# A change to a kernel

A Trainium2 kernel in raw Bass. Each change is traced through the code before it is run; then its result is given, and at the end why.

## The inputs

From the reference program:

~~~python
D_MODEL = 1024
BATCH = 1
SEQ = 1024
DEPTH = 1
SB_HEADS = 8
SB_HEAD_DIM = 64
SB_WIDTH = SB_HEADS * SB_HEAD_DIM
Q_BLOCK = 128
ML_HEADS = 4
ML_HEAD_DIM = 128
ML_WIDTH = ML_HEADS * ML_HEAD_DIM
ML_CHUNK = 64
CONV_WIDTH = 4
N_BRANCH = 2
SPLIT_SIZES = (SB_WIDTH, SB_WIDTH, SB_WIDTH, SB_WIDTH,
               ML_WIDTH, ML_WIDTH, ML_WIDTH, ML_WIDTH, ML_WIDTH,
               ML_HEADS, ML_HEADS, D_MODEL, D_MODEL)
IN_COLS = 4 * SB_WIDTH + 5 * ML_WIDTH + 2 * ML_HEADS + N_BRANCH * D_MODEL
F_GATE_OFFSET = 4 * SB_WIDTH + 5 * ML_WIDTH + ML_HEADS
DEEPNORM_ALPHA = (2.0 * DEPTH) ** 0.25
DEEPNORM_BETA = (8.0 * DEPTH) ** -0.25
LN_EPS = 1e-5
kernel_name = "hybrid_stickbreak_mlstm_deepnorm_adaln"
_drawn_inputs = setup_inputs
def setup_inputs(seed: int = 0) -> dict:
    key = jax.random.key(seed)
    ks = jax.random.split(key, 14)
    D = D_MODEL
    nrm = lambda k, shape: jax.random.normal(k, shape, jnp.float32)
    x = nrm(ks[0], (BATCH, SEQ, D))
    c = nrm(ks[1], (BATCH, D))
    w_ada = nrm(ks[2], (DEPTH, D, 3 * D)) * (0.1 * D ** -0.5)
    b_ada = 0.01 * nrm(ks[3], (DEPTH, 3 * D))
    w_in = nrm(ks[4], (DEPTH, D, IN_COLS)) * D ** -0.5
    b_in = 0.02 * nrm(ks[5], (DEPTH, IN_COLS))
    b_in = b_in.at[:, F_GATE_OFFSET:F_GATE_OFFSET + ML_HEADS].add(
        jnp.linspace(3.0, 6.0, ML_HEADS, dtype=jnp.float32))
    conv_w = nrm(ks[6], (DEPTH, CONV_WIDTH, 2 * ML_WIDTH)) * CONV_WIDTH ** -0.5
    conv_b = 0.02 * nrm(ks[7], (DEPTH, 2 * ML_WIDTH))
    ml_norm_g = 1.0 + 0.02 * nrm(ks[8], (DEPTH, ML_WIDTH))
    w_sb_proj = nrm(ks[9], (DEPTH, SB_WIDTH, D)) * (SB_WIDTH ** -0.5 * DEEPNORM_BETA)
    w_ml_proj = nrm(ks[10], (DEPTH, ML_WIDTH, D)) * (ML_WIDTH ** -0.5 * DEEPNORM_BETA)
    w_out = nrm(ks[11], (DEPTH, D, D)) * (D ** -0.5 * DEEPNORM_BETA)
    ln_g = 1.0 + 0.02 * nrm(ks[12], (DEPTH, D))
    ln_b = 0.02 * nrm(ks[13], (DEPTH, D))
    return {"x": x, "c": c, "w_ada": w_ada, "b_ada": b_ada, "w_in": w_in, "b_in": b_in,
            "conv_w": conv_w, "conv_b": conv_b, "ml_norm_g": ml_norm_g,
            "w_sb_proj": w_sb_proj, "w_ml_proj": w_ml_proj, "w_out": w_out,
            "ln_g": ln_g, "ln_b": ln_b}
def setup_inputs(seed=0):
    import zlib
    import numpy as np
    out = dict(_drawn_inputs(seed))
    spreads = {}
    factors = {'b_ada': 8.0, 'conv_b': 8.0, 'ml_norm_g': 8.0, 'ln_g': 2.89, 'ln_b': 2.747}
    for name, (base, spread) in spreads.items():
        noise = np.random.default_rng([zlib.crc32(name.encode()), seed]).standard_normal(out[name].shape)
        drawn = base * np.exp(spread * noise) if base else spread * noise
        out[name] = __import__('jax').numpy.asarray(drawn.astype(out[name].dtype))
    for name, factor in factors.items():
        out[name] = (out[name] * factor).astype(out[name].dtype)
    return out
~~~

## The kernel

This version passes the check below. Parts that the changes do not touch are left out, as marked.

~~~python
from contextlib import ExitStack
import concourse.bass as bass
from concourse import mybir
ALU = mybir.AluOpType
ACT = mybir.ActivationFunctionType
F32 = mybir.dt.float32
F32R = mybir.dt.float32r
P = 128
D = 1024
S = 1024
KT = D // P
HALF = 512
# ... lines 13 to 15 left out
NC = S // P
# ... lines 17 to 36 left out
JOB_MM = 3 * KT * 2
PRO_JOBS = 5
JOBS = ["mlk", "mlq", "mlv", "mlo", "mlz", "sbq", "sbk", "sbv", "sbz"]
JOBS_LAST = JOBS[:5] + ["gml0", "gsb0", "gsb1", "gsb2"]
NJ = len(JOBS)
# ... lines 42 to 52 left out
SLOTS = [(tb, part) for tb in range(NC) for part in range(1 if tb < 4 else 2)]
NS = len(SLOTS)
def keys(s):
# ... lines 56 to 58 left out
    return (0, HALF) if part else (HALF, (tb + 1) * P)
def n_keys(s):
    lo, hi = keys(s)
    return hi - lo
def diagonal(s):
    return SLOTS[s][1] == 0
def continues(s):
    return SLOTS[s][1] == 1
def closes(s):
    return s + 1 == NS or not continues(s + 1)
def caps(s):
    return sum(2 if diagonal(x) and n_keys(x) > P else 1 for x in range(s))
NCAP = caps(NS)
PRE = 48
PRO_K = 3
# ... lines 74 to 92 stand in the diff
             (JOB_MM * 5 + 4, 2, "z_cap", 0, 0), (JOB_MM * 5 + 20, 2, "z_log", 0, 0),
             (JOB_MM * 5 + 32, 2, "z_sum", 0, 0), (JOB_MM * 6 + 1, 2, "z_exp", 0, 0),
             (JOB_MM * 6 + 12, 2, "z_mul", 0, 0)]
    for j in range(n):
        found += [(JOB_MM * j + 24, 0, "evac", j, 0), (JOB_MM * (j + 1), 0, "evac", j, 1)]
    for c in range(2, 2 * n + 2):
        j, odd = divmod(c - 3, 2)
        found.append((JOB_MM * j + 36 + 12 * odd, 1, "split", c, 0))
    return [e[2:] for e in sorted(found) if lo < e[0] <= hi]
# ... lines 102 to 117 left out
def build_kernel(nc, x, c, w_ada, b_ada, w_in, b_in, conv_w, conv_b, ml_norm_g, w_sb_proj, w_ml_proj, w_out,
# ... lines 119 to 130 left out
    with ExitStack() as ctx:
# ... lines 132 to 135 left out
        bank = [ctx.enter_context(nc.psum_tensor(f"bank{n}", [P, HALF], F32)) for n in range(8)]
        proj_ps, z_ps, y_ps, misc_ps = bank[0:2], bank[2:4], bank[4], bank[5:8]
# ... lines 138 to 146 left out
        ident = sb("ident", [P, P])
# ... lines 148 to 154 left out
        earlier = lt("earlier", [P, P])
        barred = lt("barred", [P, P])
        sel_all = lt("sel_all", [P, NH, P])
        tok = lt("tok", [P, NC, 4, NH])
        dec = lt("dec", [P, NC, NH])
        bm = lt("bm", [P, S])
        sig = lt("sig", [P, S])
        inner = ExitStack()
        it = lambda name, shape, dt=F32: sb(name, shape, dt, inner)
        qH, qL = it("qH", [P, S], F32R), it("qL", [P, S], F32R)
        kH, kL = it("kH", [P, S], F32R), it("kL", [P, S], F32R)
        v_tok = it("v_tok", [P, NC, P])
# ... lines 167 to 173 stand in the diff
        m_vraw = it("m_vraw", [P, S])
        m_gate = it("m_gate", [P, S])
        m_ktok = it("m_ktok", [P, NC, P])
        m_vtok = it("m_vtok", [P, NC, P + 1])
        m_num = it("m_num", [P, NC, P + 1])
        m_w = it("m_w", [P, NC, P])
        m_state = it("m_state", [P, P + 1])
        m_s = it("m_s", [P, P])
        m_tmp = it("m_tmp", [P, P + 1])
        h_tok = it("h_tok", [P, 4, NC])
        h_dec = it("h_dec", [P, NC])
        h_col = it("h_col", [P, 56])
        stat = it("stat", [P, NC, 6])
        mv = it("mv", [P, NC, 2])
# ... lines 188 to 207 left out
        after = ExitStack()
        at = lambda name, shape, dt=F32: sb(name, shape, dt, after)
# ... lines 210 to 239 left out
        m_filled = [sem(f"misc_filled{n}") for n in range(2)]
        m_drained = [sem(f"misc_drained{n}") for n in range(2)]
        bm_made, bm_out, bm_in = sem("bm_made"), sem("bm_out"), sem("bm_in")
        dec_filled, dec_drained = sem("dec_filled"), sem("dec_drained")
# ... lines 244 to 247 left out
        z_done, ex_done, ez_capped = two("z_done"), two("ex_done"), two("ez_capped")
        ln_done, rem_done = two("ln_done"), two("rem_done")
        scan_done, a_done = two("scan_done"), two("a_done")
        at_filled, at_out, pv_done = two("at_filled"), two("at_out"), two("pv_done")
        y_staged, y_stored = sem("y_staged"), sem("y_stored")
        pair_split, h_cols = sem("pair_split"), sem("h_cols_done")
        conv_acc, conv_done, conv_pad = sem("conv_acc"), sem("conv_done"), sem("conv_pad")
        conv_exp, conv_cap, conv_log, conv_sig = sem("conv_exp"), sem("conv_cap"), sem("conv_log"), sem("conv_sig")
        w_sum, w_exp = sem("w_sum"), sem("w_exp")
# ... lines 257 to 273 left out
        pro_ps = [[y_ps[0:2 * NH, :], misc_ps[2][0:2 * NH, :]],
                  [proj_ps[half][:] for half in range(2)], [z_ps[half][:] for half in range(2)]]
        ada_ps = misc_ps[0]
        gate_ps = [y_ps, misc_ps[2]]
        out_ps = [proj_ps, misc_ps[0:2], z_ps]
        F_V, F_MK, F_MV, F_CHUNK, F_HN = 0, 1, 2, 3, 19
        def m_count(n, i, k):
            return i * M_PER[n] + (M_PRO[n] + k)
        def job(i, j):
# ... lines 283 to 288 stand in the diff
            return sigm if n == 0 or n > KT else yT[:, n - 1]
        wo_buffer = [raw[:, n // 2, (n % 2) * HALF:(n % 2 + 1) * HALF] for n in range(4)] + [
            w_raw[:, merge_slot(KT - 1, q)].rearrange("p k c -> p (k c)") for q in (1, 2, 3)]
        def conv_buffer(k):
            return (m_num[:, :, 0:P], sig[:].rearrange("p (c t) -> p c t", t=P))[k]
        def halves(h):
            return slice(h * HALF, (h + 1) * HALF)
# ... lines 296 to 301 left out
        def _(sp):
# ... lines 303 to 307 left out
            for row, src in rows:
                src = src.rearrange("(t p) -> t p", p=P)
                sp.dma_start(prm[row:row + src.shape[0], :], src).then_inc(params_in, 16)
# ... lines 311 to 395 left out
        def _(pool):
# ... lines 397 to 455 left out
        def _(pe):
# ... lines 457 to 462 left out
            def project(i, lo, hi, base_job=None, other_banks=0):
                for n in range(lo, hi):
                    j, r = divmod(n, JOB_MM)
                    half, r = divmod(r, JOB_MM // 2)
                    k, term = divmod(r, 3)
                    number = job(i, j) if base_job is None else base_job + j
                    first = chunk(i, 2 * j) if base_job is None else 2 * (base_job + j)
                    slot0 = (2 * PRO_JOBS + 2 * j if base_job is None else first) % 3
                    if half == 0 and term == 0 and k % 4 == 0:
                        pe.wait_ge(wL_done, first + (k // 4 + 1))
                    if r == 0:
                        pe.wait_ge(drained[half], number - other_banks)
                    if r == 0 and number == J_GATES + 1:
                        pe.wait_ge(at_out[half], NH * NS)
                    slot = (slot0 + k // 4) % 3
                    w = (wL if term == 2 else wH)[:, slot, k % 4]
                    a = (hL if term == 1 else hH)[:, k, halves(half)]
                    ins = t.matmul(banks(number)[half][:], w, a, start=(r == 0), stop=(r == JOB_MM // 2 - 1))
                    if r == JOB_MM // 2 - 1:
                        ins.then_inc(filled[half], 1)
                    elif half == 1 and r == 11:
                        ins.then_inc(w_first_used, 1)
            pe.wait_ge(consts, 5)
            pe.wait_ge(params_in, 16 * 7)
            t.transpose(misc_ps[0][:, 0:P], prm[:], ident[:]).then_inc(m_filled[0], 1)
            def ada_columns(d):
                pe.wait_ge(ada_summed, d + 1)
                pe.wait_ge(m_drained[0], d + 1)
                for what in range(2):
                    ins = t.matmul(ada_ps[:, what:what + 1], a_acc[:, d % 2, 0, what], ones[:, 0:1],
                                   start=True, stop=True)
                ins.then_inc(ada_done, 1)
            def turn_x(d):
                pe.wait_ge(x_cols_in[d], 16)
                for n in range(2):
                    if n == 0:
                        pe.wait_ge(mod_done, 2 * d + 2)
                    elif d:
                        pe.wait_ge(m_drained[n], d)
                    for q in range(4):
                        ins = t.transpose(misc_ps[n][:, q * P:(q + 1) * P], x_rows[:, 4 * n + q, d * P:(d + 1) * P],
                                          ident[:])
                    ins.then_inc(m_filled[n], 1)
            def tile_of(k, first, last):
# ... lines 507 to 509 left out
                for n in range(first, last):
                    w = [z[:, PRO_K * (k // 4) + n, k % 4, 0:P if n else 2 * NH] for z in (w_proH, w_proL)]
                    for half in range(2):
                        ins = split_product(pro_ps[n][half], w, (hH[:, k, halves(half)], hL[:, k, halves(half)]),
                                            k, KT)
                        if k == KT - 1:
                            ins.then_inc(filled[half], 1)
            def gate_columns():
                pe.wait_ge(q_exp, 3)
                for n in range(2):
                    pe.wait_ge(m_drained[n], M_PRO[n] - 1)
                    for q in range(4):
                        cc = 4 * n + q
                        ins = t.transpose(misc_ps[n][:, q * P:(q + 1) * P], r_q[:, cc * P:(cc + 1) * P], ident[:])
                    ins.then_inc(m_filled[n], 1)
                for h in range(NH):
                    ins = t.matmul(misc_ps[2][:, h * NC:(h + 1) * NC], sel_all[32:64, h, :],
                                   r_q[32:64, P - 1:S:P], start=True, stop=True)
                ins.then_inc(dec_filled, 1)
# ... lines 529 to 539 left out
            for n in range(PRO_K, PRO_JOBS):
                project(0, 0, JOB_MM, base_job=n, other_banks=1 if n == PRO_K else 0)
            gate_columns()
            def transposes(bank_no, srcs):
                for q, src in enumerate(srcs):
                    ins = t.transpose(misc_ps[bank_no][:, q * P:(q + 1) * P], src, ident[:])
                ins.then_inc(m_filled[bank_no], 1)
            def scores(i, s):
# ... lines 548 to 572 stand in the diff
                lo, hi = keys(s)
                tt = slice((tb % 4) * P, (tb % 4 + 1) * P)
                if SLOTS[s] == (4, 0):
                    pe.wait_ge(y_staged, i * 2 + 1)
                n = (hi - lo) // P
                for b in range(n):
                    j = lo // P + b
                    for h in range(2):
# ... lines 581 to 587 stand in the diff
            def mlstm_first(i, s):
                if s >= 4:
                    cc = s - 4
# ... lines 591 to 597 stand in the diff
                    if cc == 0:
                        pe.wait_ge(state_zero, i + 1)
                    t.matmul(misc_ps[1][:, 0:P + 1], m_ktok[:, cc], m_vtok[:, cc], start=True, stop=True)\
                        .then_inc(m_filled[1], 1)
# ... lines 602 to 609 stand in the diff
            def mlstm_third(i, s):
                if s == 0:
                    for n in range(2):
                        pe.wait_ge(m_drained[n], m_count(n, i, F_V))
                        if n == 0:
                            pe.wait_ge(drained[1], job(i, -2) + 1)
                        transposes(n, [next_v[:, cc * P:(cc + 1) * P] for cc in range(4 * n, 4 * n + 4)])
                if s == 2:
                    for n in range(2):
                        pe.wait_ge(m_drained[n], m_count(n, i, F_MK))
                        if n == 0:
                            pe.wait_ge(conv_done, i * 2 + 1)
                        transposes(n, [m_k[:, cc * P:(cc + 1) * P] for cc in range(4 * n, 4 * n + 4)])
                if s == 3:
                    for n in range(2):
                        pe.wait_ge(m_drained[n], m_count(n, i, F_MV))
                        if n == 0:
# ... lines 627 to 651 stand in the diff
                for n in range(2):
                    pe.wait_ge(hn_done, i * NC + 4 * n + 4)
                    pe.wait_ge(m_drained[n], m_count(n, i, F_HN))
                    transposes(n, [m_num[:, cc, 0:P] for cc in range(4 * n, 4 * n + 4)])
            for i in range(NH):
                iteration(i, i == NH - 1)
            for n in range(J_GATES + 1, J_MERGE):
                project(0, 0, JOB_MM, base_job=n, other_banks=1)
            def merge_tile(m, u, first):
                for r in range(1 if first else 0, 3):
                    kt = NH if r else KT
                    for half in range(2):
                        pe.wait_ge(drained[half], merge_job(m, r) - 1)
                        for k in range(kt):
# ... lines 666 to 672 left out
                            ins = split_product(banks(merge_job(m, r))[half][:],
                                                (wH[:, slot, k % 4], wL[:, slot, k % 4]), [z[:, k, halves(half)] for z in a], k, kt)
                            if r == 0 and half == 1 and k == 3:
                                ins.then_inc(w_first_used, 1)
                        ins.then_inc(filled[half], 1)
# ... lines 678 to 684 left out
            pe.wait_ge(dec_drained, 1)
            for n in range(2):
                t.matmul(gate_ps[n][:], ones[:], g_acc[:, halves(n)], start=True, stop=True).then_inc(gate_filled, 1)
            def out_product(n, half, k):
                y = [z[n % Y_BUFS][:, k] for z in (yH, yL)]
                ins = split_product(out_ps[n % 3][half][:], y, (hH[:, k, halves(half)], hL[:, k, halves(half)]), k, KT)
                if k == KT - 1:
                    ins.then_inc(filled[half], 1)
            for half in range(2):
                pe.wait_ge(drained[half], J_OUT - 1)
                pe.wait_ge(m_drained[half], m_count(half, NH, 0))
# ... lines 696 to 711 left out
        def _(act):
# ... lines 713 to 715 left out
            a.activation(small[:, 0:KT], cols[:, ROW_C:ROW_C + KT], ACT.Exp, scale=-1.0).then_inc(c_exp, 1)
# ... lines 717 to 735 left out
            def shifted(d):
# ... lines 737 to 739 left out
                for n in range(2):
                    act.wait_ge(m_filled[n], d + 2 - n)
                    a.activation(h_raw[:, d % 2, halves(n)], misc_ps[n][:], ACT.Identity, scale=mod[:, 1, d:d + 1],
                                 bias=mod[:, 0, d:d + 1]).then_inc(m_drained[n], 1)
                for n in range(2):
                    act.wait_ge(m_drained[n], d + 2 - n)
                a.activation(hH[:, d], h_raw[:, d % 2], ACT.Copy).then_inc(hH_done, 1)
# ... lines 747 to 766 left out
            for n in range(PRO_JOBS):
# ... lines 768 to 783 left out
                if n == 2:
                    act.wait_ge(rows_in, 16 * 8)
                    a.activation(r_e[:], r_f[:], ACT.Exp, scale=-1.0).then_inc(f_ln, 1)
                    act.wait_ge(f_ln, 1)
                    a.activation(r_e[:], r_e[:], ACT.Ln, bias=1.0).then_inc(f_ln, 1)
                if n == 3:
                    for q in range(1, 4):
                        r = slice(32 * q, 32 * q + 32)
                        act.wait_ge(q_rows, q)
                        a.activation(r_q[r, :], r_q[r, :], ACT.Exp).then_inc(q_exp, 1)
            def odds(i, s):
# ... lines 795 to 802 stand in the diff
                for h in range(2):
                    act.wait_ge(ez_capped[h], i * NCAP + caps(s + 1))
                    if s > 1:
                        act.wait_ge(a_done[h], i * NS + s - 1)
                    a.activation(rem[s % 2][h][:, 0:w], ez[s % 2][h][:, 0:w], ACT.Ln, bias=1.0).then_inc(ln_done[h], 1)
                for h in range(2):
# ... lines 809 to 820 stand in the diff
                act.dma_start(dst[:, halves(tc)], y_stage[:]).then_inc(y_stored, 16)
            def gate_exp(dst, half, number, row):
                act.wait_ge(filled[half], number + 1)
                a.activation(dst[:, halves(half)], banks(number)[half][:], ACT.Exp, bias=ncols[:, row:row + 1],
                             scale=-1.0).then_inc(drained[half], 1)
            def gate_job(m):
# ... lines 827 to 831 left out
            def tasks(i, lo, hi, last):
                for what, n, half in events(lo, hi):
                    if what == "split":
                        cc = n
                        j3, odd = divmod(cc - 3, 2)
# ... lines 837 to 849 left out
                    if what == "z_exp":
                        act.wait_ge(z_sum, i + 1)
                        a.activation(sig[:], sig[:], ACT.Exp, scale=-1.0).then_inc(sig_done, 1)
# ... lines 853 to 856 left out
                    if name[0] == "g":
                        if half == 0:
                            act.wait_ge(pair_split, i * 4 + 4)
                            act.wait_ge(sig_used, i * 2 + 1)
                            act.wait_ge(m_filled[1], m_count(1, i, F_V) + 1)
# ... lines 862 to 871 left out
                    elif name == "mlo":
                        act.wait_ge(filled[half], number + 1)
                        if half == 0:
                            act.wait_ge(m_drained[1], m_count(1, i, 0))
# ... lines 876 to 883 left out
                    else:
                        if half == 0:
                            act.wait_ge(pair_split, i * 4 + 4)
                            if name == "sbv":
                                act.wait_ge(m_filled[1], m_count(1, i, F_V) + 1)
# ... lines 889 to 891 left out
            def conv_exps(i, k):
                act.wait_ge(conv_acc, i * 4 + 2 * k + 2)
                if k:
                    act.wait_ge(sig_used, i * 2 + 1)
                a.activation(conv_buffer(k), by_chunk((m_k, m_q)[k][:]), ACT.Exp, scale=-1.0).then_inc(conv_exp, 1)
            def conv_sigmoid(i, k):
                act.wait_ge(conv_cap, i * 2 + k + 1)
                e = conv_buffer(k)
                a.activation(e, e, ACT.Ln, bias=1.0).then_inc(conv_log, 1)
                act.wait_ge(conv_log, i * 2 + k + 1)
                a.activation(e, e, ACT.Exp, scale=-1.0).then_inc(conv_sig, 1)
            def token_major(i, bank_fill, dst):
                for n in range(2):
# ... lines 905 to 933 stand in the diff
                act.wait_ge(sig_log, i * 2 + 1)
# ... lines 935 to 965 stand in the diff
                    split_high(g % 3, 16 * (g // 3 + 1), (filled[1], J_GATES))
                    act.wait_ge(sig_used, 2 * NH)
                    gate_job(GATE_0)
                for n in range(2):
                    act.wait_ge(m_drained[n], m_count(n, i, F_HN) + 1)
                dst = yml_dram[i] if isinstance(i, int) else yml_dram[bass.ds(i, 1)].rearrange("a p s -> (a p) s")
                act.dma_start(dst, m_w[:].rearrange("p a b -> p (a b)")).then_inc(yml_stored, 16)
            for i in range(NH):
                iteration(i, i == NH - 1)
            def gate_sigmoid(n):
# ... lines 976 to 979 left out
                a.activation(z[:], z[:], ACT.Exp, scale=-1.0).then_inc(g_done, 1)
            def branch_high(n):
                act.wait_ge(y_in[n % 2], 16 * (n // 2 + 1))
                a.activation(ybH[n // NH][:, n % NH], stage[:, n % 2], ACT.Copy).then_inc(yb_H, 1)
# ... lines 984 to 1018 left out
            def w_out_high(lo, hi):
                for n in range(lo, hi):
# ... lines 1021 to 1023 left out
                    a.activation(hH[:, n // 2, halves(n % 2)], wo_buffer[n % 7], ACT.Copy).then_inc(woH_done, 1)
            def y_high_first(n, rows):
                a.activation(yH[n][:, rows], yT[:, rows, n * P:(n + 1) * P], ACT.Copy).then_inc(yH_first, 1)
            def y_high(n):
                if n >= Y_BUFS:
                    act.wait_ge(filled[1], J_OUT + n - Y_BUFS + 1)
                a.activation(yH[n % Y_BUFS][:], yT[:, :, n * P:(n + 1) * P], ACT.Copy).then_inc(yH_done, 1)
# ... lines 1031 to 1056 left out
        def _(dve):
# ... lines 1058 to 1060 left out
            dve.wait_ge(m_filled[0], 1)
            link(v.tensor_copy(cols[:], misc_ps[0][:, 0:P]))
            link(v.tensor_scalar(cols[:, 0:4], cols[:, 0:4], SB_SCALE, None, ALU.mult))
            v.tensor_scalar(ncols[:], cols[:], -1.0, None, ALU.mult).then_inc(m_drained[0], 1)
            dve.wait_ge(m_drained[0], 1)
# ... lines 1066 to 1071 left out
            def ada_rows(d):
# ... lines 1073 to 1075 left out
                for k in range(KT):
                    acc, row = a_acc[:, d % 2, k % 2], a_raw[:, d % A_BUFS, k]
# ... lines 1078 to 1131 left out
            def row_columns():
# ... lines 1133 to 1143 left out
                ends = by(bm[r, :])[:, :, P - 1:P].to_broadcast((32, NC, P))
# ... lines 1145 to 1194 left out
            def split_pair(i):
                dve.wait_ge(drained[1], job(i, -3) + 1)
                for n, (src, hi, lo) in enumerate(((next_k, kH, kL), (next_q, qH, qL))):
                    v.tensor_copy(hi[:], src[:]).then_inc(pair_split, 1)
                    dve.wait_ge(pair_split, i * 4 + (2 * n + 1))
                    v.tensor_tensor(lo[:], src[:], hi[:], ALU.subtract).then_inc(pair_split, 1)
            def cap_odds(i, s):
                w = n_keys(s)
                for h in range(2):
                    e = ez[s % 2][h]
                    dve.wait_ge(ex_done[h], i * NS + s + 1)
# ... lines 1206 to 1212 left out
            def stick_left(i, s):
                w = n_keys(s)
                for h in range(2):
                    r = rem[s % 2][h]
                    dve.wait_ge(rem_done[h], i * NS + s + 1)
                    if continues(s):
                        dve.wait_ge(scan_done[h], i * NS + s)
# ... lines 1220 to 1223 left out
            def gate_y(i, tc):
                for h in range(2):
                    dve.wait_ge(pv_done[h], i * NS + (4 if tc == 0 else NS))
                dve.wait_ge(y_stored, i * 32 + (credit + 16 * tc))
                v.tensor_tensor(y_stage[:], y_ps[:], g_cur[:, halves(tc)], ALU.mult).then_inc(y_staged, 1)
            def tasks(i, lo, hi, last):
                for what, n, half in events(lo, hi):
                    if what == "split":
                        scale = SB_SCALE if (not last and n // 2 < NJ and JOBS[n // 2] == "sbq") else 1.0
                        split_low((2 * PRO_JOBS + n) % 3, chunk(i, n) + 1, scale)
                        continue
                    if what == "o_cap":
                        for h in range(2):
                            dve.wait_ge(drained[h], job(i, 3) + 1)
                        v.tensor_scalar(m_gate[:], m_gate[:], EXP_CAP, None, ALU.min).then_inc(o_capped, 1)
                    elif what == "z_cap":
                        cap_sig(i * 2 + 1)
                    elif what == "z_sum":
                        dve.wait_ge(sig_log, i * 2 + 2)
                        dve.wait_ge(o_log, i + 1)
                        v.tensor_tensor(sig[:], sig[:], m_gate[:], ALU.add).then_inc(z_sum, 1)
                    elif what == "z_mul":
                        dve.wait_ge(drained[1], job(i, 4) + 1)
                        dve.wait_ge(sig_done, i * 2 + 2)
                        v.tensor_tensor(m_gate[:], sig[:], m_vraw[:], ALU.mult).then_inc(sig_used, 1)
                        dve.wait_ge(sig_used, i * 2 + 2)
                        dve.sem_inc(m_gate_done, 1)
# ... lines 1251 to 1253 left out
            def pair_gate(i):
                dve.wait_ge(sig_done, i * 2 + 1)
                v.tensor_tensor(g_cur[:], next_g[:], sig[:], ALU.mult).then_inc(sig_used, 1)
                dve.wait_ge(sig_used, i * 2 + 1)
            def conv_sum(i, k):
                which, half = ("k", "q")[k // 2], k % 2
                dst = (m_k, m_q)[k // 2][:, halves(half)]
                tap = lambda j: h_col[:, H_TAP[which] + j:H_TAP[which] + j + 1]
                src = lambda j: conv_in[:, half * HALF + j:half * HALF + j + HALF]
                dve.wait_ge(drained[half], job(i, k // 2) + 1)
                link(v.tensor_scalar(dst, src(3), tap(3), h_col[:, H_CB[which]:H_CB[which] + 1], ALU.mult, ALU.add))
                for j in (2, 1):
                    link(v.scalar_tensor_tensor(out=dst, in0=src(j), scalar=tap(j), in1=dst, op0=ALU.mult,
                                                op1=ALU.add))
                v.scalar_tensor_tensor(out=dst, in0=src(0), scalar=tap(0), in1=dst, op0=ALU.mult, op1=ALU.add)\
                    .then_inc(conv_acc, 1)
            def conv_bound(i, k):
                dve.wait_ge(conv_exp, i * 2 + k + 1)
                v.tensor_scalar(conv_buffer(k), conv_buffer(k), EXP_CAP, None, ALU.min).then_inc(conv_cap, 1)
            def conv_silu(i, k):
                dst = (m_k, m_q)[k][:].rearrange("p (c t) -> p c t", t=P)
                dve.wait_ge(conv_sig, i * 2 + k + 1)
                v.scalar_tensor_tensor(out=dst, in0=conv_buffer(k), scalar=ML_SCALE if k else 1.0, in1=dst,
                                       op0=ALU.mult, op1=ALU.mult).then_inc(conv_done, 1)
            def chunk_weights(i):
                dve.wait_ge(bm_in, i * 16 + 16)
                u = h_tok[:, 0, :].unsqueeze(2).to_broadcast((P, NC, P))
                link(v.tensor_tensor(m_w[:], m_w[:], u, ALU.add))
                v.scalar_tensor_tensor(out=m_w[:], in0=m_w[:], scalar=0.0,
                                       in1=barred[:].unsqueeze(1).to_broadcast((P, NC, P)),
                                       op0=ALU.min, op1=ALU.add).then_inc(w_sum, 1)
            def weighted_keys(i):
                for n in range(2):
                    dve.wait_ge(m_filled[n], m_count(n, i, F_MK) + 1)
                    w = h_tok[:, 3, 4 * n:4 * n + 4].unsqueeze(2).to_broadcast((P, 4, P))
                    v.tensor_tensor(m_ktok[:, 4 * n:4 * n + 4], misc_ps[n][:].rearrange("p (a b) -> p a b", a=4), w,
                                    ALU.mult).then_inc(m_drained[n], 1)
            def chunk_scores(i, cc):
                dve.wait_ge(m_filled[0], m_count(0, i, F_CHUNK + 2 * cc) + 1)
                if cc == 0:
                    dve.wait_ge(w_exp, i + 1)
                v.tensor_tensor(m_s[:], misc_ps[0][:, 0:P], m_w[:, cc], ALU.mult).then_inc(m_drained[0], 1)
                dve.wait_ge(m_filled[1], m_count(1, i, F_CHUNK + 2 * cc) + 2)
# ... lines 1297 to 1308 stand in the diff
                if cc:
                    aggregate(cc - 1)
                dve.wait_ge(m_drained[0], m_count(0, i, F_CHUNK + 2 * cc) + 2)
                link.mark(v.bn_stats(stat[:, cc], m_num[:, cc, 0:P]))
            def newton(y, var, tmp):
                link(v.tensor_tensor(tmp, y, y, ALU.mult))
# ... lines 1315 to 1317 left out
            def norm_head(i):
# ... lines 1319 to 1321 left out
                aggregate(NC - 1)
# ... lines 1323 to 1330 left out
                for cc in range(NC):
                    v.tensor_scalar(m_num[:, cc, 0:P], m_num[:, cc, 0:P], mv[:, cc, 0:1], rr[:, cc:cc + 1],
                                    ALU.subtract, ALU.mult).then_inc(hn_done, 1)
            def gate_head(i):
                for n in range(2):
                    dve.wait_ge(m_gate_done, i + 1)
                    dve.wait_ge(m_filled[n], m_count(n, i, F_HN) + 1)
                    v.scalar_tensor_tensor(out=m_w[:, 4 * n:4 * n + 4].rearrange("p a b -> p (a b)"),
                                           in0=misc_ps[n][:], scalar=h_col[:, H_NG:H_NG + 1],
                                           in1=m_gate[:, halves(n)], op0=ALU.mult, op1=ALU.mult)\
# ... lines 1341 to 1365 stand in the diff
                tasks(i, -1, 24, last)
# ... lines 1367 to 1393 stand in the diff
                        split_low(g % 3, g + 1)
                gate_head(i)
            for i in range(NH):
                link.enter(0, 0)
                iteration(i, i == NH - 1)
                link.base, link.k = link.base + link.k, 0
# ... lines 1400 to 1432 left out
            def merge_tile(m, u, first, last):
# ... lines 1434 to 1442 left out
                row = lambda half: yT[:, bass.ds(m, 1), halves(half)].rearrange("p a s -> p (a s)")
# ... lines 1444 to 1454 left out
                for half in range(2):
# ... lines 1456 to 1461 left out
                    v.tensor_tensor(row(half), row(half), m_prod[:], ALU.add).then_inc(yT_done, 1)
# ... lines 1463 to 1494 left out
            def norm_tile(n, last):
                q, r = n % 2, n // 2
                row, c0 = res[:, q], 8 * q
# ... lines 1498 to 1528 left out
def kernel(**inputs):
# ... lines 1530 to 1534 left out
    for name in _INS:
        a = _np.ascontiguousarray(inputs[name])
        arrays[f"in_{name}"] = a
        args.append(nc.dram_tensor(f"in_{name}", a.shape, mybir.dt.from_np(a.dtype), kind="ExternalInput").ap())
# ... lines 1539 to 1542 left out
~~~

## The check

Each version is built for the chip and then run in the instruction-level simulator with its race detector on. The run must end, and the outputs must be finite and agree with the reference within bounds. A version can fail by a data race, a semaphore race, a deadlock, NaN or inf, wrong values, a read of memory that it has not written, or a refusal by the build. The simulator fills memory that was never written with NaN and refuses most reads of bytes that still belong to an earlier tile. The race detector takes semaphore waits and drains, with what follows from them, as order. Queue order serves between TensorE's matmuls and transposes, except in the row-tile case below; on another engine it does not order a compute instruction's write after an earlier compute instruction's read, whatever the distance. It also counts as data races, when nothing orders them, two engines on one PSUM bank and 32-partition quadrant, reads included; two matmuls from different row tiles of one tiling mode into one bank and quadrant; and two Pool instructions in which different Q7 cores both read or both write the same 16 partitions, the cores being counted from each operand's start partition. A wait on an engine's compute instruction covers its earlier compute instructions. Most reads of SBUF or PSUM bytes last written under another tensor's name are refused, padding included.

## Change 1, to the kernel above

~~~diff
--- before.py
+++ after.py
@@ -74,19 +74,11 @@
 PRO_CHUNKS = 2 * PRO_K
 A_BUFS = 3
 Y_BUFS = 4
-def segments():
-    at, out = PRE, []
-    for s in range(NS):
-        sizes = (8, 8, 16) if s < 3 else (7, 6, 14)
-        row = [at]
-        for n in sizes:
-            at += n
-            row.append(at)
-        out.append(row)
-    return out, JOB_MM * NJ
-def tail():
-    at = segments()[0][-1][-1]
-    return [at, at + (JOB_MM * NJ - at) // 2, JOB_MM * NJ]
+GROUPS = [PRE, 83, 118] + [148 + 26 * n for n in range(NS - 1)]
+JOBS_END = JOB_MM * 9
+def stretch(g):
+    lo, hi = (GROUPS + [JOBS_END])[g:g + 2]
+    return lo, lo + (hi - lo) // 4, lo + (hi - lo) // 2, hi
 def events(lo, hi):
     n = NJ
     found = [(JOB_MM * 4 + 4, 2, "o_cap", 0, 0), (JOB_MM * 4 + 15, 2, "o_log", 0, 0),
@@ -167,7 +159,7 @@
         g_cur = it("g_cur", [P, S])
         ez = [[it(f"ez{b}{h}", [P, HALF]) for h in range(2)] for b in range(2)]
         rem = [[it(f"rem{b}{h}", [P, HALF]) for h in range(2)] for b in range(2)]
-        at_sb = [it(f"at{h}", [P, HALF]) for h in range(2)]
+        at_sb = [[it(f"at{b}{h}", [P, HALF]) for h in range(2)] for b in range(2)]
         y_stage = it("y_stage", [P, HALF])
         conv_in = it("conv_in", [P, 4 + S])
         m_q, m_k = it("m_q", [P, S]), it("m_k", [P, S])
@@ -283,6 +275,7 @@
             return i * NJ + (PRO_JOBS + j)
         def chunk(i, c_):
             return i * 2 * NJ + (2 * PRO_JOBS + c_)
+        turned_ps = [misc_ps[2], z_ps[1]]
         def banks(number):
             return z_ps if number > J_GATES and (number - J_GATES) % 2 else proj_ps
         def gate_buffer(n):
@@ -548,25 +541,33 @@
                 tb = SLOTS[s][0]
                 lo, hi = keys(s)
                 tt, kk = slice(tb * P, (tb + 1) * P), slice(lo, hi)
+                if s == 0:
+                    pe.wait_ge(pair_split, i * 4 + 4)
                 for h in range(2):
                     r = slice(64 * h, 64 * h + 64)
-                    if s > 1:
-                        pe.wait_ge(at_out[h], i * NS + s - 1)
-                    elif s > 0:
+                    if h and s != 1:
+                        if i or s:
+                            pe.wait_ge(at_out[h], i * NS + max(s - 1, 0))
+                    elif i or s:
                         pe.wait_ge(ex_done[h], i * NS + s)
-                    elif h == 0:
-                        pe.wait_ge(pair_split, i * 4 + 4)
                     ps = z_ps[h][:, 0:hi - lo]
                     t.matmul(ps, qH[r, tt], kH[r, kk], start=True, stop=False)
                     t.matmul(ps, qH[r, tt], kL[r, kk], start=False, stop=False)
                     t.matmul(ps, qL[r, tt], kH[r, kk], start=False, stop=True).then_inc(z_done[h], 1)
             def turn_weights(i, s):
-                for h in range(2):
-                    if s + 1 < NS:
+                for h in (1, 0):
+                    if h and s < NS - 1:
                         pe.wait_ge(ex_done[h], i * NS + s + 2)
+                    elif h:
+                        pe.wait_ge(at_out[h], i * NS + s)
+                    elif i or s:
+                        pe.wait_ge(at_out[h], i * NS + s)
+                    else:
+                        pe.wait_ge(dec_drained, 1)
                     pe.wait_ge(a_done[h], i * NS + s + 1)
                     for b in range(n_keys(s) // P):
-                        ins = t.transpose(z_ps[h][:, b * P:(b + 1) * P], ez[s % 2][h][:, b * P:(b + 1) * P], ident[:])
+                        ins = t.transpose(turned_ps[h][:, b * P:(b + 1) * P], ez[s % 2][h][:, b * P:(b + 1) * P],
+                                          ident[:])
                     ins.then_inc(at_filled[h], 1)
             def weighted_values(i, s):
                 tb = SLOTS[s][0]
@@ -581,7 +582,7 @@
                         if b == 0:
                             pe.wait_ge(at_out[h], i * NS + s + 1)
                         ins = t.matmul(y_ps[64 * h:64 * h + 64, tt], v_tok[:, j, 64 * h:64 * h + 64],
-                                       at_sb[h][:, b * P:(b + 1) * P], start=b == 0 and not continues(s),
+                                       at_sb[s % 2][h][:, b * P:(b + 1) * P], start=b == 0 and not continues(s),
                                        stop=b == n - 1 and closes(s), skip_group_check=True)
                         if b == n - 1:
                             ins.then_inc(pv_done[h], 1)
@@ -591,7 +592,7 @@
                     tt = slice(cc * P, (cc + 1) * P)
                     if cc == 0:
                         pe.wait_ge(conv_done, i * 2 + 2)
-                    pe.wait_ge(m_drained[0], m_count(0, i, F_CHUNK + 2 * cc))
+                    pe.wait_ge(m_drained[0], m_count(0, i, F_CHUNK + 2 * cc) - (1 if cc else 0))
                     t.matmul(misc_ps[0][:, 0:P], m_k[:, tt], m_q[:, tt], start=True, stop=True)\
                         .then_inc(m_filled[0], 1)
                     pe.wait_ge(m_drained[1], m_count(1, i, F_CHUNK + 2 * cc))
@@ -602,8 +603,8 @@
                     t.matmul(misc_ps[1][:, 2 * P:3 * P + 1], m_q[:, tt], m_state[:], start=True, stop=True)\
                         .then_inc(m_filled[1], 1)
             def mlstm_second(i, s):
-                if s >= 4:
-                    cc = s - 4
+                if s >= 5:
+                    cc = s - 5
                     pe.wait_ge(m_drained[0], m_count(0, i, F_CHUNK + 2 * cc) + 1)
                     t.matmul(misc_ps[0][:, 2 * P:3 * P + 1], m_s[:], m_vtok[:, cc], start=True, stop=True)\
                         .then_inc(m_filled[0], 1)
@@ -627,25 +628,20 @@
                             pe.wait_ge(drained[1], job(i, 2) + 1)
                         transposes(n, [m_vraw[:, cc * P:(cc + 1) * P] for cc in range(4 * n, 4 * n + 4)])
             def iteration(i, last):
-                segs, _ = segments()
                 project(i, 0, PRE)
-                for s in range(NS):
-                    start, _, middle, end = segs[s]
-                    mlstm_first(i, s)
-                    if s > 1:
-                        weighted_values(i, s - 2)
-                    scores(i, s)
-                    project(i, start, middle)
-                    if s > 0:
-                        turn_weights(i, s - 1)
-                    mlstm_second(i, s)
-                    mlstm_third(i, s)
-                    project(i, middle, end)
-                weighted_values(i, NS - 2)
-                ends = tail()
-                project(i, ends[0], ends[1])
-                turn_weights(i, NS - 1)
-                project(i, ends[1], ends[2])
+                for g in range(NS + 2):
+                    if g >= 2:
+                        turn_weights(i, g - 2)
+                    if g >= 3:
+                        weighted_values(i, g - 3)
+                    if g <= NS:
+                        mlstm_second(i, g)
+                    if g < NS:
+                        mlstm_first(i, g)
+                        scores(i, g)
+                        mlstm_third(i, g)
+                    lo, _, _, hi = stretch(g)
+                    project(i, lo, hi)
                 weighted_values(i, NS - 1)
                 if last:
                     project(0, 0, JOB_MM, base_job=J_GATES)
@@ -795,8 +791,6 @@
                 w = n_keys(s)
                 for h in range(2):
                     act.wait_ge(z_done[h], i * NS + s + 1)
-                    if s > 1:
-                        act.wait_ge(at_filled[h], i * NS + s - 1)
                     a.activation(ez[s % 2][h][:, 0:w], z_ps[h][:, 0:w], ACT.Exp).then_inc(ex_done[h], 1)
             def remainders(i, s):
                 w = n_keys(s)
@@ -809,12 +803,13 @@
                     r = rem[s % 2][h][:, 0:w]
                     act.wait_ge(ln_done[h], i * NS + s + 1)
                     a.activation(r, r, ACT.Exp, scale=-1.0).then_inc(rem_done[h], 1)
-            def turned(i, s, h):
+            def turned(i, s):
                 w = n_keys(s)
-                act.wait_ge(at_filled[h], i * NS + s + 1)
-                if s > 0:
-                    act.wait_ge(pv_done[h], i * NS + s)
-                a.activation(at_sb[h][:, 0:w], z_ps[h][:, 0:w], ACT.Copy).then_inc(at_out[h], 1)
+                for h in (1, 0):
+                    act.wait_ge(at_filled[h], i * NS + s + 1)
+                    if i * NS + s > 1:
+                        act.wait_ge(pv_done[h], i * NS + s - 1)
+                    a.activation(at_sb[s % 2][h][:, 0:w], turned_ps[h][:, 0:w], ACT.Copy).then_inc(at_out[h], 1)
             def store_y(i, tc):
                 act.wait_ge(y_staged, i * 2 + tc + 1)
                 dst = ysb_dram[i] if isinstance(i, int) else ysb_dram[bass.ds(i, 1)].rearrange("a p s -> (a p) s")
@@ -905,29 +900,12 @@
                     act.wait_ge(m_filled[n], m_count(n, i, bank_fill) + 1)
                     a.activation(dst[:, 4 * n:4 * n + 4, 0:P], misc_ps[n][:].rearrange("p (a b) -> p a b", a=4),
                                  ACT.Copy).then_inc(m_drained[n], 1)
-            def place0(i, s):
-                if s == 6:
-                    store_y(i, 0)
             def load_forget_row(i):
                 row = bm_dram[i:i + 1, :] if isinstance(i, int) else bm_dram[bass.ds(i, 1), :]
                 act.wait_ge(bm_out, 16)
                 act.wait_ge(yml_stored, i * 16 + 16)
                 act.dma_start(m_w[:].rearrange("p c t -> p (c t)"), row.broadcast_to((P, S))).then_inc(bm_in, 16)
-            def place1(i, s):
-                if s == 0:
-                    load_forget_row(i)
-                    token_major(i, F_V, v_tok)
-            def place2(i, s):
-                if s == 0:
-                    conv_exps(i, 0)
-                if s == 1:
-                    conv_sigmoid(i, 0)
-                    act.wait_ge(w_sum, i + 1)
-                    a.activation(m_w[:], m_w[:], ACT.Exp).then_inc(w_exp, 1)
-                if s == 3:
-                    token_major(i, F_MV, m_vtok)
             def iteration(i, last):
-                segs, _ = segments()
                 act.wait_ge(sig_capped, i * 2 + 1)
                 a.activation(sig[:], sig[:], ACT.Ln, bias=1.0).then_inc(sig_log, 1)
                 tasks(i, -1, 24, last)
@@ -935,31 +913,40 @@
                 a.activation(sig[:], sig[:], ACT.Exp, scale=-1.0).then_inc(sig_done, 1)
                 tasks(i, 24, PRE, last)
                 for s in range(NS):
-                    p0, p1, p2, p3 = segs[s]
+                    p0, p1, p2, p3 = stretch(s)
+                    if s >= 2:
+                        turned(i, s - 2)
                     odds(i, s)
+                    if s == 2:
+                        conv_exps(i, 1)
                     if s == 3:
-                        conv_exps(i, 1)
+                        token_major(i, F_MV, m_vtok)
                     tasks(i, p0, p1, last)
-                    place0(i, s)
                     remainders(i, s)
-                    if s == 3:
+                    if s == 0:
+                        load_forget_row(i)
+                        token_major(i, F_V, v_tok)
+                    if s == 2:
                         conv_sigmoid(i, 1)
+                    if s == 7:
+                        store_y(i, 0)
                     tasks(i, p1, p2, last)
-                    if s > 0:
-                        turned(i, s - 1, 0)
-                        turned(i, s - 1, 1)
-                    place1(i, s)
-                    place2(i, s)
+                    if s == 0:
+                        conv_exps(i, 0)
+                    if s == 2:
+                        act.wait_ge(w_sum, i + 1)
+                        a.activation(m_w[:], m_w[:], ACT.Exp).then_inc(w_exp, 1)
                     tasks(i, p2, p3, last)
-                ends = tail()
-                tasks(i, ends[0], ends[1], last)
-                turned(i, NS - 1, 0)
-                turned(i, NS - 1, 1)
+                    if s == 0:
+                        conv_sigmoid(i, 0)
+                turned(i, NS - 2)
                 act.wait_ge(var_done, i + 1)
                 a.activation(small[:, 24:32], small[:, 16:24], ACT.Ln, bias=EPS).then_inc(rstd_ln, 1)
                 act.wait_ge(rstd_ln, i + 1)
                 a.activation(small[:, 24:32], small[:, 24:32], ACT.Exp, scale=-0.5).then_inc(rstd_exp, 1)
-                tasks(i, ends[1], ends[2], last)
+                tasks(i, GROUPS[NS], GROUPS[NS + 1], last)
+                turned(i, NS - 1)
+                tasks(i, GROUPS[NS + 1], JOBS_END, last)
                 store_y(i, 1)
                 if last:
                     g = C_GATES + 2
@@ -1297,12 +1284,12 @@
                 v.scalar_tensor_tensor(out=m_state[:], in0=m_state[:], scalar=h_dec[:, cc:cc + 1],
                                        in1=misc_ps[1][:, 0:P + 1], op0=ALU.mult, op1=ALU.add)\
                     .then_inc(m_drained[1], 1)
+                v.tensor_scalar(m_tmp[:], misc_ps[1][:, 2 * P:3 * P + 1], h_tok[:, 1, cc:cc + 1], None, ALU.mult)\
+                    .then_inc(m_drained[1], 1)
             def aggregate(cc):
                 link.mark(v.bn_aggr(mv[:, cc], stat[:, cc]))
             def chunk_values(i, cc):
-                dve.wait_ge(m_filled[0], m_count(0, i, F_CHUNK + 2 * cc) + 2)
-                v.tensor_scalar(m_tmp[:], misc_ps[1][:, 2 * P:3 * P + 1], h_tok[:, 1, cc:cc + 1], None, ALU.mult)\
-                    .then_inc(m_drained[1], 1)
+                dve.wait_ge(m_filled[0], m_count(0, i, F_CHUNK + 2 * cc) + (2 if cc == NC - 1 else 3))
                 dve.wait_ge(m_drained[1], m_count(1, i, F_CHUNK + 2 * cc) + 2)
                 v.tensor_tensor(m_num[:, cc], misc_ps[0][:, 2 * P:3 * P + 1], m_tmp[:], ALU.add)\
                     .then_inc(m_drained[0], 1)
@@ -1341,25 +1328,7 @@
                         .then_inc(m_drained[n], 1)
                 for n in range(2):
                     dve.wait_ge(m_drained[n], m_count(n, i, F_HN) + 1)
-            def place0(i, s):
-                if s >= 4:
-                    chunk_scores(i, s - 4)
-            def place1(i, s):
-                if s == 0:
-                    conv_sum(i, 1)
-                if s == 1:
-                    conv_bound(i, 0)
-            def place2(i, s):
-                if s == 0:
-                    pair_gate(i)
-                if s == 1:
-                    chunk_weights(i)
-                    conv_sum(i, 2)
-                if s == 2:
-                    conv_sum(i, 3)
-                    weighted_keys(i)
             def iteration(i, last):
-                segs, end = segments()
                 split_pair(i)
                 cap_sig(i * 2)
                 head_columns(i, last)
@@ -1367,27 +1336,37 @@
                 conv_sum(i, 0)
                 tasks(i, 24, PRE, last)
                 for s in range(NS):
-                    p0, p1, p2, p3 = segs[s]
-                    place0(i, s)
+                    p0, p1, p2, p3 = stretch(s)
+                    if s >= 5:
+                        chunk_values(i, s - 5)
+                    if s >= 4:
+                        chunk_scores(i, s - 4)
                     cap_odds(i, s)
+                    if s == 1:
+                        conv_silu(i, 0)
                     if s == 2:
-                        conv_silu(i, 0)
-                    if s == 3:
                         conv_bound(i, 1)
-                    if s == 5:
+                    if s == 6:
                         gate_y(i, 0)
                     tasks(i, p0, p1, last)
                     stick_left(i, s)
-                    if s == 3:
+                    tasks(i, p1, p2, last)
+                    if s == 0:
+                        conv_sum(i, 1)
+                        pair_gate(i)
+                        conv_bound(i, 0)
+                    if s == 1:
+                        chunk_weights(i)
+                        conv_sum(i, 3)
+                    if s == 2:
+                        weighted_keys(i)
                         conv_silu(i, 1)
-                    if s >= 4:
-                        chunk_values(i, s - 4)
-                    tasks(i, p1, p2, last)
-                    place1(i, s)
-                    place2(i, s)
                     tasks(i, p2, p3, last)
+                    if s == 0:
+                        conv_sum(i, 2)
+                chunk_values(i, NC - 1)
                 norm_head(i)
-                tasks(i, segs[-1][3], end, last)
+                tasks(i, GROUPS[NS], JOBS_END, last)
                 gate_y(i, 1)
                 if last:
                     for g in range(C_GATES + 2, C_GATES + 5):
~~~

### Trace

1. Hunks in order.
- `segments`/`tail` become `GROUPS`, `JOBS_END`, `stretch`.
- `at_sb` gains a second buffer.
- `turned_ps = [misc_ps[2], z_ps[1]]` is new.
- `scores` and `turn_weights` get new waits and banks.
- `weighted_values` reads `at_sb[s % 2]`.
- `mlstm_first` relaxes its `m_drained[0]` wait; `mlstm_second` moves one slot later.
- The PE iteration is re-pipelined.
- ACT: `odds` loses its `at_filled` wait, `turned` is rewritten, the tasks are re-ordered.
- DVE: the `m_tmp` op moves into `chunk_scores`, `chunk_values` waits for +3, and `conv_*` and the chunk steps move.

2. Ranges. `SLOTS` has 4 + 8 = 12 entries, so NS = 12. `GROUPS` has 3 + 11 = 14 entries, ending 382 (index 12), 408 (index 13); `JOBS_END` is 432. PE covers 0..48, then groups 0..13 to 432. ACT covers stretches 0..11 (48..382), then 382..408 and 408..432. DVE covers 48..382, then 382..432. No event is lost or repeated. At g = 13 come turn(11) and values(10); values(11) follows the loop.

3. Is `ez[s % 2]` overwritten while PE still transposes it? The removed wait was `at_filled[h] >= s - 1`. ACT now runs `turned(i, s - 2)` before `odds(i, s)`, and that waits `at_filled[h], i * NS + s - 1` for both heads. Slots 0 and 1 of a later head follow the waits in `turned` for 10 and 11. The same wait has moved, so the order stands.

4. z_ps. Bank z_ps[0] now holds scores only; scores(s) waits `ex_done[0] >= i*NS + s`, the previous exp. Bank z_ps[1] alternates: turn(s) waits `ex_done[1] >= s + 2` (exp of s+1), and scores(s+2) waits `at_out[1] >= s + 1` (turned(s)). Trips:
- scores(1) waits `ex_done[1] >= 1`.
- turn(0) waits 2; scores(2) waits `at_out[1] >= 1`.
- turn(10) waits `ex_done[1] >= 12`; turn(11) waits `at_out[1] >= 11`.
- scores(0) of the next head waits `at_out[1] >= 12`.

No PE write meets an ACT read in this bank. For i = 0, s = 0 the wait is still `pair_split`, as before.

5. Does misc_ps[2] have another user? `gate_columns` fills it and DVE drains it under `dec_drained`; turn(0) of head 0 waits `dec_drained, 1`. Each later turn waits `at_out[0] >= i*NS + s`, the preceding ACT read. The last user is `gate_ps[1]`; before that PE passes `at_out[half], NH * NS`. The printed loop users of the misc banks are otherwise banks 0 and 1. The dec matmuls' 32-row tile finished before the drain, so row tiles do not overlap.

6. `at_sb`. turned(s) overwrites the buffer of s-2, waiting `pv_done >= i*NS + s - 1`, exactly values(s-2). At s = 0 of head 1 it waits 11, which is slot 10 of head 0. Only global slots 0 and 1 skip, both untouched buffers. values(s) waits `at_out >= s + 1`. The added tiles cost 4 KiB per partition; the full sum cannot be formed because allocations are left out.

7. misc_ps[0]. Fills: first0 (g=4), second0, first1 (g=5), second1, ... DVE drains: scores0, values0, scores1, ... With base F_CHUNK, first1 needs drained base+1 (scores0), so it may be issued before values0. Does values0 then read the bank while first1 writes it? `chunk_values` waits +3, which is first1. second1 waits base+3: scores0, values0, scores1. So PE stays off the bank during both DVE reads. For cc = 7 there is no first8, and the wait is +2, met by second7 at g = 12. The next fill there waits `hn_done`. First matmuls with start=True touch groups already closed, so cleared bits lose nothing.

8. misc_ps[1] and `m_tmp`. `chunk_scores` waits `m_filled[1]` +2, updates `m_state`, writes `m_tmp`; two drains per chunk as before, and first(cc+1) waits both. values(cc-1) reads `m_tmp` just before scores(cc) writes it on DVE, and queue order does not protect that. values(cc-1) ends with `dve.wait_ge(m_drained[0], ... + 2)`, the increment of that very read, so the write is ordered. `m_s` is rewritten after first(cc), hence after second(cc-1). The aggregate of stat(cc-1) follows a wait on `m_tmp` of cc, issued after bn_stats(cc-1). The lines before aggregate(NC-1) are left out.

9. Convolution. conv_sum runs 0, 1, 2, 3 still. The mlk half-1 evacuation is event 48, before conv_sum(1); mlq half 0 is 72, inside 65..83, before conv_sum(2); half 1 is 96, inside 91..100, before conv_sum(3). The ACT wait protecting `conv_in` is left out. ACT conv_exps(0) needs conv_sum(1); DVE reaches it after tasks 56..65 with nothing ACT has yet to do. conv_sigmoid(0) needs conv_bound(0), ahead of DVE tasks 65..83. conv_exps(1) at s = 2 waits conv_acc 4 and `sig_used`, both from slots 0 and 1. conv_silu(1) ends before first(0) at g = 4, which waits `conv_done` 2.

10. Other inputs. third(3) needs drained job 2, event 144, within 118..148 of ACT slot 2. F_V, F_MK, F_MV still drain in order: ACT s=0, DVE s=2, ACT s=3. m_w is summed at DVE s=1, exponentiated at ACT s=2, and `w_exp` is awaited by scores0. v_tok of the next head is written only after a fill behind values(11).

11. y_ps. gate_y(0) at DVE s=6 needs values(3), PE g=6, ahead of scores(6). values(4) at g=7 waits `y_staged`. store_y(0) is ACT s=7, before gate_y(1) needs it. values(0) of the next head waits `at_out`, behind ACT's store_y(1).

12. A cycle? PE group g needs a_done of g-2, exp of g-1, turned(g-3), scores of chunk g-5: all from earlier slots. ACT tasks of slot s wait PE matmuls of group s at most. At the end, ACT waits `var_done`; DVE needs second7, issued at the head of g=12 before its projections, whose inputs up to 382 are split. Event 408 waits the project ending at 408, before turn(11). No circle appears.

13. Weighing: every moved or removed wait has a replacement. The riskiest access is DVE's read of misc_ps[0] in `chunk_values` next to the early first(cc+1); the +3 wait closes it. Remaining doubt lies in left-out Pool lines and space. The forecast is a pass.

Verdict before the run: it passes the check (chance of passing: 80 in 100).

### Result

The version passed the check. It also gave the right result on a Trainium2 chip.

## Why change 1 passed

A near version failed with a data race:

~~~text
PsumBankConflict: PSUM bank conflict (core 0): DVE READ(bank5) and the earlier PE WRITE(bank5) both use PSUM bank 5, partitions 0-31, and nothing orders them: the earlier instruction is PE instruction #624 and engine DVE is only synchronized with PE instructions through #623.
Prior Instruction I-1425 :  PE Matmult wait:S[misc_drained0]>=14 out=[dt.float32@bank5_set:[[512, 128], [1, 128]]] in=[dt.float32@m_q_set+128:[[1024, 128], [1, 128]], dt.float32@m_k_set+128:[[1024, 128], [1, 128]]] start_tensor_calc=True stop_tensor_calc=True tile_size=(128, 128) tile_position=(0, 0)  update:S[misc_filled0]++1
[cut]
~~~

From that version to this one:

~~~diff
--- before.py
+++ after.py
@@ -557,6 +557,8 @@
             def turn_weights(i, s):
                 for h in (1, 0):
-                    if h:
-                        pe.wait_ge(ex_done[h], i * NS + min(s + 2, NS))
+                    if h and s < NS - 1:
+                        pe.wait_ge(ex_done[h], i * NS + s + 2)
+                    elif h:
+                        pe.wait_ge(at_out[h], i * NS + s)
                     elif i or s:
                         pe.wait_ge(at_out[h], i * NS + s)
@@ -1288,5 +1290,5 @@
                 link.mark(v.bn_aggr(mv[:, cc], stat[:, cc]))
             def chunk_values(i, cc):
-                dve.wait_ge(m_filled[0], m_count(0, i, F_CHUNK + 2 * cc) + 2)
+                dve.wait_ge(m_filled[0], m_count(0, i, F_CHUNK + 2 * cc) + (2 if cc == NC - 1 else 3))
                 dve.wait_ge(m_drained[1], m_count(1, i, F_CHUNK + 2 * cc) + 2)
                 v.tensor_tensor(m_num[:, cc], misc_ps[0][:, 2 * P:3 * P + 1], m_tmp[:], ALU.add)\
~~~

The place most likely to break is `misc_ps[0]`, which is `bank[5]`. `mlstm_first` now waits for one drain fewer (`- (1 if cc else 0)`), so the score matmul of chunk cc+1 may start once `chunk_scores(cc)` has drained, before `chunk_values(cc)` reads the same bank.

Fills run first(0), second(0), first(1): base+1, base+2, base+3. In this version `(2 if cc == NC - 1 else 3)` makes DVE wait for base+3, so first(1) has finished before the read. The following fill, second(1), waits for drain base+3, which counts scores(0), values(0) and scores(1), so it cannot meet that read either. The last chunk has no successor, and +2 suffices.

The near version waited for +2 throughout. Its message shows a PE matmul on `m_q_set+128` and `m_k_set+128`, which is chunk 1, with `S[misc_drained0]>=14`, and DVE synchronized only through #623 while that matmul is #624. The DVE instruction is not named, but the printed lines leave only the `m_num` add of chunk 0: `second(0)`, whose fill its +2 awaits, is the PE matmul issued just before `first(1)`, and `chunk_scores(1)` waits for `first(1)` itself. The other differing lines concern `z_ps[1]`, which is `bank[3]`, not the bank in the message: they make turn(11) wait for ACT's read in `turned` of slot 10, where the near version waited only for the exp of slot 11.

The rule is in the PSUM page of the Trainium skill: two engines on one bank and quadrant collide even at disjoint columns, so columns 0 to 127 and 256 to 384 do not separate them. The message agrees. The near version on a chip: not run.

The trace in hindsight. Step 7 decided it, and step 13 named the same access and the +3 wait. Recounted, its numbers hold: with the message's 14 as base+1, base is 13.

Two steps are worded falsely. Step 4 says "z_ps[0] now holds scores only", but `pro_ps`, `out_ps` and `banks` also use `z_ps`; the words hold within the heads' loop, and the conclusion stands. Step 12 lists turned(g-3) and says "all from earlier slots", but scores(g) also waits `at_out[1]` for turned(g-2), which ACT runs at the head of its slot g; that needs turn(g-2), issued earlier in the same PE group, and values(g-4), issued in an earlier group, so there is still no cycle.

The passing runs settle the doubts about space and the left-out Pool lines in steps 6 and 13, and for the checker those about `conv_in` in step 9 and `aggregate(NC-1)` in step 8, both of which rested on left-out lines.

To carry over. When a producer's wait on a PSUM bank is relaxed so that its next fill, of other columns in the same bank and quadrant, may precede the consumer's read, check that the reader waits for that extra fill too, and that the last trip, which has no next fill, waits for one less.
